# A change to a kernel

A Trainium2 kernel in raw Bass. Each change is traced through the code before it is run; then its result is given, and at the end why.

## The inputs

From the reference program:

~~~python
D_MODEL = 1024
BATCH = 1
SEQ = 256
DEPTH = 2
CHUNK = 64
Q_BLOCK = 128
EPS = 1e-6
ML_HEADS = 4
ML_HD = 256
ML_W = ML_HEADS * ML_HD
ML_CONV = 4
GLA_HEADS = 4
GLA_DK = 64
GLA_DV = 128
GLA_WK = GLA_HEADS * GLA_DK
GLA_W = GLA_HEADS * GLA_DV
GLA_RANK = 16
GLA_TAU = 16.0
DSA_HEADS = 4
DSA_HD = 128
DSA_W = DSA_HEADS * DSA_HD
IDX_HEADS = 8
IDX_DIM = 64
TOPK_MAX = 256
REL_BUCKETS = 32
REL_MAX_DIST = 128
D_MIX = ML_W + GLA_W + DSA_W
COLUMN_LAYOUT = (
    ('ml_q', ML_W), ('ml_k', ML_W), ('ml_v', ML_W), ('ml_o', ML_W), ('ml_z', ML_W),
    ('ml_i', ML_HEADS), ('ml_f', ML_HEADS),
    ('gla_q', GLA_WK), ('gla_k', GLA_WK), ('gla_v', GLA_W), ('gla_a', GLA_RANK), ('gla_r', GLA_W),
    ('dsa_q', DSA_W), ('dsa_k', DSA_W), ('dsa_v', DSA_W), ('dsa_z', DSA_W),
    ('idx_q', IDX_HEADS * IDX_DIM), ('idx_k', IDX_DIM), ('idx_w', IDX_HEADS),
)
N_IN = sum(width for _, width in COLUMN_LAYOUT)
DEPTH_2 = 1
D_FF = 2816
A_HEADS = 8
A_HEAD_DIM = 64
def setup_inputs(seed=0):
    out = dict(first_inputs(seed))
    for name, value in second_inputs(seed + 1).items():
        if name != "x":
            out[name + "_2"] = value
    return out
def setup_inputs(seed=0):
    import zlib
    import numpy as np
    out = dict(_drawn_inputs(seed))
    spreads = {}
    factors = {'ml_conv_b': 6.504,
     'ml_b_i': 64.0,
     'ml_norm_g': 4.247,
     'gla_b_a': 8.0,
     'gla_norm_g': 6.184,
     'dsa_q_g': 8.0,
     'dsa_k_g': 8.0,
     'rel_bias': 3.843,
     'ffn1_norm_2': 3.202,
     'mix_norm_2': 3.166,
     'gmlp_ln_g_2': 8.0,
     'gmlp_ln_b_2': 51.002,
     'gmlp_b_s_2': 4.285,
     'b_gate_2': 8.0,
     'ffn2_norm_2': 3.488}
    for name, (base, spread) in spreads.items():
        noise = np.random.default_rng([zlib.crc32(name.encode()), seed]).standard_normal(out[name].shape)
        drawn = base * np.exp(spread * noise) if base else spread * noise
        out[name] = jnp.asarray(drawn.astype(out[name].dtype))
    for name, factor in factors.items():
        out[name] = (out[name] * factor).astype(out[name].dtype)
    return out
~~~

## The kernel

This version passes the check below. Parts that the changes do not touch are left out, as marked.

~~~python
from contextlib import ExitStack
import numpy as np
import concourse.bass as bass
from concourse import mybir
F32 = mybir.dt.float32
F32R = mybir.dt.float32r
I32 = mybir.dt.int32
ALU = mybir.AluOpType
ACT = mybir.ActivationFunctionType
AX_X = mybir.AxisListType.X
P = 128
D = 1024
T = 256
# ... lines 14 to 16 left out
RAW = 5
RING = 5
SLOT = 1024
R_IK, R_IQ, R_DQ, R_DK, R_GQ, R_GK, R_GV, R_DV = 1, 2, 6, 8, 10, 12, 14, 16
R_MQ, R_MV, R_DZ, R_GR, R_MO, R_MZ, R_END = 18, 34, 38, 42, 46, 54, 62
DQ_SLOT = 6
MQ_SLOT = 26
GATED = R_END - R_DZ
# ... lines 25 to 30 left out
FFN_SLOTS = 3 * FFN_TILES
MIX_IN_SLOTS, GATE_SLOTS, BRANCH_SLOTS, MIX_OUT_SLOTS = 20, 16, 8, 8
FFN1_AT = LAYERS * LAYER_SLOTS
MIX_AT = FFN1_AT + FFN_SLOTS
BRANCH_AT = MIX_AT + MIX_IN_SLOTS + GATE_SLOTS
# ... lines 36 to 58 left out
def on_vector(p):
    if p < 0:
        return p in (-RING, -RING + 1)
    if p < LAYER_SLOTS:
        if p == 8:
# ... lines 64 to 74 stand in the diff
C_SEL = C_LEV + (LEVELS - 1) * P
C_CAUS = C_SEL + 4 * P
C_END = C_CAUS + 3 * P
HOT = 384
YS = 4
V_G, V_MG, V_GG, V_DQ, V_DK, V_GAINS = 0, 8, 16, 20, 21, 22
V_CW, V_CB, V_GB, V_BI, V_BF, V_WA = 22, 86, 102, 104, 105, 106
# ... lines 82 to 84 left out
NEG = -1e30
BARRED, TAKEN = -1e38, -3e38
# ... lines 87 to 98 left out
def build(nc, d, out):
    ctx = ExitStack()
    with ctx:
        def sb(name, shape, dt=F32):
            return ctx.enter_context(nc.sbuf_tensor(name, shape, dt))
        def sem(name):
            return ctx.enter_context(nc.semaphore(name))
        raw = sb("raw", [P, RAW, SLOT])
        ring = sb("ring", [P, RING, 2, SLOT], F32R)
        const = sb("const", [P, C_END])
# ... lines 109 to 118 left out
        rms = sb("rms", [P, 1024])
# ... lines 120 to 122 left out
        score = sb("score", [P, 384])
        top8 = sb("top8", [P, 16])
        kf = sb("kf", [P, 16])
        qf = sb("qf", [P, 16])
# ... lines 127 to 133 stand in the diff
        gb = sb("gb", [P, 2, T])
        gs = sb("gs", [P, 3, 512])
        qke = sb("qke", [P, 2, 2, 2, T])
        gat = sb("gat", [P, 1536])
        gv = sb("gv", [P, 2, 512])
        ca = sb("ca", [P, 2, T])
        ex = sb("ex", [P, 4, T])
        mq = sb("mq", [P, 8, T])
# ... lines 142 to 144 left out
        rden = sb("rden", [P, T])
# ... lines 146 to 160 left out
        relu4 = lg[:, :, :].rearrange("p a t -> p (a t)").rearrange("p (h n) -> p h n", h=4)
# ... lines 162 to 166 left out
        hot = emr[0:64, :, :].rearrange("p a t -> p (a t)")[:, 0:HOT]
        hot_r = ys[0:64, 2, :, :].rearrange("p a t -> p (a t)")[:, 0:HOT]
        rb_r, rb_hi = ys[0:64, 3, 0, 0:4], ys[0:64, 3, 0, 8:12]
        rows_r = ys[0:64, 0, :, :].rearrange("p a t -> p (a t)")
        dtok = y[:, 0:8, :].rearrange("p a t -> p (a t)").rearrange("p (r n) -> p r n", r=4)
# ... lines 172 to 177 stand in the diff
        ident = const[:, C_ID:C_ID + P]
        ones = const[:, C_ONE:C_ONE + P]
        tri = const[:, C_TRI:C_TRI + P]
        names = """g_in const_in par_in par2_in rb_in bias_ps bias_sb bias_out bias_in pads hi y_hi y_lo x_f x_hi b_hi b_lo rest_in tap
        dve_steps act_steps pool_steps slots_used evac gated
# ... lines 183 to 189 stand in the diff
        S = {n: sem(n) for n in names}
        slot_in = [sem(f"slot_in{s}") for s in range(RAW)]
        lo = [sem(f"lo{s}") for s in range(RAW)]
# ... lines 193 to 197 left out
        def _(sp):
            def fetch(g, slot):
                p = g % LAYER_SLOTS
                if g < FFN1_AT and DQ_SLOT <= p < DQ_SLOT + 8:
                    first, q = slot - (p - DQ_SLOT) % 4, (p - DQ_SLOT) % 4
                    src = d["w"][first:first + 4, :, 2 * P * q:2 * P * (q + 1)].rearrange("j p n -> p j n")
                    sp.dma_start(raw[:, g % RAW, :].rearrange("p (j n) -> p j n", j=4), src)\
                        .then_inc(slot_in[g % RAW], 16)
                else:
                    sp.dma_start(raw[:, g % RAW, :], d["w"][slot]).then_inc(slot_in[g % RAW], 16)
# ... lines 208 to 216 left out
            sp.dma_start(const[:, C_LEV:], d["const"][:, C_LEV:]).then_inc(S["rest_in"], 16)
# ... lines 218 to 226 left out
            for g in range(RAW, TOTAL_SLOTS):
                sp.wait_ge(lo[g % RAW], g // RAW)
# ... lines 229 to 239 left out
        def _(pool):
            def split(p, reg=0, per=0):
# ... lines 242 to 251 stand in the diff
            pool.wait_ge(S["rb_in"], 64)
            pool.tensor_copy(hot_r, hot)
            pool.tensor_copy(rb_hi, rb[:])
            pool.tensor_copy(rb_r[0:32, :], rb[0:32, :]).then_inc(S["bias_r"], 1)
            pool.wait_ge(S["bias_r"], 1)
            pool.tensor_tensor(rb_r[32:64, :], rb[32:64, :], rb_hi[32:64, :].bitcast(F32), ALU.subtract)\
                .then_inc(S["bias_r"], 1)
            pool.wait_ge(S["bias_r"], 2)
# ... lines 260 to 262 left out
            for it in range(LAYERS):
# ... lines 264 to 282 left out
                def clear_rows():
                    pool.wait_ge(S["slots_used"], it * LAYER_SLOTS + 1)
                    pool.memset(rows_r.bitcast(F32), 0.0).then_inc(S["rows_hi"], 1)
# ... lines 286 to 314 left out
        def _(act):
# ... lines 316 to 321 left out
            def inverse_root(n, v, r, ready, count, done):
                act.wait_ge(ready, count)
                step(act.activation(r, v, ACT.Ln))
                act.activation(r, r, ACT.Exp, scale=-0.5).then_inc(done, 1)
# ... lines 326 to 328 left out
            def split(p, reg=0, per=0):
# ... lines 330 to 332 left out
                act.wait_ge(slot_in[g % RAW], reg * (16 * per // RAW) + 16 * (g // RAW + 1))
                act.activation(ring[:, g % RING, 0, :], raw[:, g % RAW, :], ACT.Copy).then_inc(S["hi"], 1)
# ... lines 335 to 364 left out
            act.dma_start(const[:, 0:C_LEV], d["const"][:, 0:C_LEV]).then_inc(S["const_in"], 16)
            early(None, par, V_G, range(4, KT))
            act.dma_start(par[:, V_MG:], d["par"][0][:, V_MG:]).then_inc(S["par_in"], 16)
            split(-RING + 2)
            squares(0)
# ... lines 370 to 376 stand in the diff
                split(p)
            for it in range(LAYERS):
                act.wait_ge(S["par_in"], it * 16 + 16)
                def row_results():
# ... lines 381 to 384 left out
                    act.activation(iwr[0:8, :], rows[96:104, :], ACT.Copy).then_inc(S["evac"], 1)
                def early_result(r):
                    act.wait_ge(S["early"], it * EARLY + r + 1)
                    act.sem_inc(S["evac"], 1)
                def evacuate(r):
                    act.wait_ge(S["slots_used"], it * LAYER_SLOTS + slots_until(r))
                    src = ps[r % 4]
# ... lines 392 to 401 left out
                    elif r < R_MV:
                        m = r - R_MQ
                        if m >= 2:
                            act.wait_ge(S["mqk_in"], it * 16 + (m - 1))
                        ins = act.activation(ca[:, m % 2, :], src[:, 0:T], ACT.Identity,
                                             scale=par[:, V_CW + 4 * m + 3:V_CW + 4 * m + 4],
                                             bias=par[:, V_CB + m:V_CB + m + 1])
                    elif r < R_DZ:
                        m = r - R_MV
                        if m == 0:
                            act.wait_ge(S["lev_ps"], it * (LEVELS + 1) + LEVELS + 1)
# ... lines 413 to 423 stand in the diff
                    step(act.activation(gate[0:4, G_E, :], gate[0:4, G_E, :], ACT.Exp, scale=-1.0))
                    act.activation(gate[0:4, G_E, :], gate[0:4, G_E, :], ACT.Ln, bias=1.0).then_inc(S["gateln"], 1)
# ... lines 426 to 435 left out
                def forget_softplus():
                    act.wait_ge(S["gl_abs"], it + 1)
                    step(act.activation(gs[:, 1, :], gs[:, 1, :], ACT.Exp, scale=-1.0))
                    act.activation(gs[:, 1, :], gs[:, 1, :], ACT.Ln, bias=1.0).then_inc(S["gl_ln"], 1)
                def decay_top(h):
                    act.wait_ge(S["rows"], it * 4 + h + 1)
                    act.activation(emr[:, h, :], ps[6 + h % 2][:, T:2 * T], ACT.Exp, scale=-1.0).then_inc(S["emr_in"], 1)
                def decay(h):
                    act.wait_ge(S["dec_d"], it * 4 + h + 1)
                    act.activation(dec[:, h, :], dec[:, h, :], ACT.Exp, scale=-1.0).then_inc(S["dec_e"], 1)
                def level_exp(lv):
# ... lines 447 to 449 left out
                    n, half = 1 << lv, 1 << (lv - 1)
                    dst = gs[:, 2, :].rearrange("p (m n) -> p m n", n=n)
                    src = gs[:, 1, :].rearrange("p (m n) -> p m n", n=n)
# ... lines 453 to 455 left out
                def across():
                    act.wait_ge(S["lev_ps"], it * (LEVELS + 1) + LEVELS + 1)
                    for e in range(2):
                        act.activation(gax[:, e, :, :].rearrange("p a t -> p (a t)"), ps[6 + e][:, 0:T],
                                       ACT.Copy).then_inc(S["levx_ev"], 1)
                def dsa_square(w, tt):
                    if w:
                        act.wait_ge(S["evac"], it * R_END + R_DK + tt + 1)
                    else:
                        act.wait_ge(S["tokT"], it * 4 + 2)
                    for h in range(4):
                        c = 8 * w + 4 * tt + h
                        out = sqs[:, c * P:(c + 1) * P] if w else dtok[:, tt, h * P:(h + 1) * P]
                        ins = act.activation(out, dtok[:, 2 * w + tt, h * P:(h + 1) * P], ACT.Square,
                                             accum_out=kf[:, c:c + 1])
                    ins.then_inc(S["dsq"], 1)
                def dsa_across(w, c):
                    act.wait_ge(S["tokT"], it * 4 + 2 * w + c + 1)
                    dst = dqk[:, 4 * w + 2 * c:4 * w + 2 * c + 2, :].rearrange("p a t -> p (a t)")
# ... lines 475 to 478 left out
                    ins.then_inc(S["dqk_in"], 1)
                def rows_hi():
                    act.wait_ge(S["arow"], it * 3 + 3)
                    act.wait_ge(S["rows_hi"], it * 2 + 1)
                    act.activation(rows_r[0:4, :], gate[0:4, G_M:G_FM + 1, :].rearrange("p r t -> p (r t)"), ACT.Copy)\
                        .then_inc(S["rows_hi"], 1)
                def gla_square():
                    act.wait_ge(S["dl"], it * 3 + 3)
# ... lines 487 to 489 left out
                def ml_square(g):
                    act.wait_ge(S["gated"], it * GATED + (R_MO - R_DZ + 4 * g + 4))
                    act.activation(mq[:, 4 * g:4 * g + 4, :].rearrange("p a t -> p (a t)"),
# ... lines 493 to 499 stand in the diff
                    act.dma_start(par[:], d["par"][it + 1]).then_inc(S["par_in"], 16)
                def load_bias():
                    act.wait_ge(S["bias_out"], 16)
                    for u, (h0, nh, n, first) in enumerate(((0, 4, P, T - 1), (0, 2, T, P - 1), (2, 2, T, P - 1))):
                        src = bass.AP(bias_rows, h0 * P * HOT + first, [[HOT - 1, P], [P * HOT, nh], [1, n]])
                        act.dma_start(biasm[:, u, :].rearrange("p (h n) -> p h n", h=nh), src)\
                            .then_inc(S["bias_in"], 16)
                def dsa_exp(u):
                    act.wait_ge(S["dl_max"], it * 3 + u + 1)
# ... lines 509 to 516 stand in the diff
                    act.activation(pT[:, u, :], ps[4 + u % 2][:, :], ACT.Copy).then_inc(S["dT_ev"], 1)
                def dsa_out(g):
                    act.wait_ge(S["dpv"], it * 2 + g + 1)
                    act.activation(y[:, 4 + 2 * g:6 + 2 * g, :].rearrange("p a t -> p (a t)"), ps[4 + g][:, :],
                                   ACT.Copy, scale=0.5).then_inc(S["dpv_ev"], 1)
                def gla_outs():
                    act.wait_ge(S["gout"], it + 1)
                    for c in range(2):
                        act.activation(y[:, 2 * c:2 * c + 2, :].rearrange("p a t -> p (a t)"), ps[6 + c][:, :],
                                       ACT.Copy).then_inc(S["gout_ev"], 1)
                def gla_root():
                    log_and_exp()
# ... lines 529 to 535 stand in the diff
                        act.wait_ge(S["slots_used"], it * LAYER_SLOTS + (IN_SLOTS + i - YS + 1))
                    act.activation(ys[:, i % YS, 0, :], y[:, i, :], ACT.Copy).then_inc(S["y_hi"], 1)
                def ml_root(g):
                    log_and_exp()
                    inverse_root(it, var[:, 0:512], rms[:, 0:512], S["hvar"], it * 2 + g + 1, S["hrms"])
# ... lines 541 to 634 left out
            def m_evacuate(r):
                done = MIX_AT + (r + 1 if r < 8 else 12 if r < 10 else 16 if r < 12 else r + 5)
                act.wait_ge(S["slots_used"], done)
                src = ps[r % 4]
# ... lines 639 to 644 left out
                else:
                    c, dst = r - 16, mq if r < 24 else dqk
                    ins = act.activation(dst[:, c % 8, :], src[:, 0:T], ACT.Tanh, scale=0.5,
                                         bias=gains2[:, U_B + c:U_B + c + 1])
                ins.then_inc(S["evac"], 1)
# ... lines 650 to 657 stand in the diff
                if h >= 2:
                    act.wait_ge(S["a_pv"], h - 1)
                act.activation(pml[:, h % 2, :], ps[7][:, 0:384], ACT.Copy).then_inc(S["a_T_ev"], 1)
# ... lines 661 to 664 left out
            def gelu_tanh(c):
                act.wait_ge(S["ge_t"], c + 1)
                act.activation(gs[:, c % 2, :], gs[:, c % 2, :], ACT.Tanh, scale=GELU_B).then_inc(S["ge_e"], 1)
            def branch_hi(k):
# ... lines 669 to 673 left out
                act.activation(branch(k, 0), branch_in(k), ACT.Copy).then_inc(S["b_hi"], 1)
# ... lines 675 to 704 left out
            def merged(n):
# ... lines 706 to 730 left out
        def _(dve):
            step = Steps(dve, S["dve_steps"])
            tt, ts, stt = dve.tensor_tensor, dve.tensor_scalar, dve.scalar_tensor_tensor
            def flat(ap):
                return ap.rearrange("p a t -> p (a t)")
            def refine(v, r):
                step(tt(v, v, r, ALU.mult))
                step(tt(v, v, r, ALU.mult))
                step(stt(r, v, -3.0, r, ALU.add, ALU.mult))
            def mean_square(dst, src, n, done):
                ts(dst, src, 1.0 / n, EPS, ALU.mult, ALU.add).then_inc(done, 1)
# ... lines 742 to 794 left out
            def update_x(n, slots, by):
                for b in range(4):
# ... lines 797 to 800 left out
                    dst = flat(x[:, 2 * b:2 * b + 2, :])
# ... lines 802 to 820 left out
            for it in range(LAYERS):
                def rows_lo():
# ... lines 823 to 830 left out
                def evacuated(r):
                    dve.wait_ge(S["evac"], it * R_END + r + 1)
# ... lines 833 to 856 left out
                def index_sum(p):
                    for e in range(2):
                        h = 2 * p + e
                        dve.wait_ge(S["idx_relu"], it * 8 + h + 1)
                        for k, (a, b) in enumerate(((0, P), (P, 3 * P))):
                            src, w = ps[4 + e][:, a:b], iw[:, k, h:h + 1]
# ... lines 863 to 871 left out
                def forget_abs():
                    dve.wait_ge(S["gl_x"], it + 1)
                    stt(gs[:, 1, :], gs[:, 0, :], -1.0, gs[:, 0, :], ALU.mult, ALU.max).then_inc(S["gl_abs"], 1)
# ... lines 875 to 885 left out
                def top(rounds):
                    for _ in range(rounds):
                        dve.max(top8[:, 0:8], score[:, 0:P])
                        step(dve.max(top8[:, 8:16], score[:, P:3 * P]))
# ... lines 890 to 896 stand in the diff
                    ts(dec[:, h, T:3 * P], ps[6 + h % 2][:, P:T], aT[:, 1, h:h + 1], 0.0, ALU.subtract, ALU.max)\
# ... lines 898 to 915 stand in the diff
                    ref = b[:, :, :, half - 1:half].broadcast_to((P, 2, T // n, n))
                    if lv >= 3:
# ... lines 918 to 930 left out
                def level_take(lv):
                    if lv == 0:
                        dve.wait_ge(S["lev_ps"], it * (LEVELS + 1) + 1)
                    n, half = (1 << lv, (1 << lv) // 2) if lv else (P, 0)
# ... lines 935 to 937 left out
                    for e in range(2):
                        src = ps[6 + e][:, :].rearrange("p (a m n) -> p a m n", a=4, n=n)[:, :, :, half:]
                        dst = gat4[:, e, :, :].rearrange("p a (m n) -> p a m n", n=n)[:, :, :, half:]
# ... lines 941 to 950 left out
                def dsa_logit(u):
                    dve.wait_ge(S["bias_in"], it * 48 + 48)
                    dve.wait_ge(S["dl_ps"], it * 3 + u + 1)
                    nh, n = (4, P) if u == 0 else (2, T)
                    pen = score[:, 0:P] if u == 0 else score[:, P:3 * P]
                    for q in range(nh):
                        at = slice(q * n, (q + 1) * n)
                        f = q if u == 0 else 4 + 2 * (u - 1) + q
                        ins = stt(lg[:, u, at], ps[4 + u % 2][:, at], qf[:, f:f + 1], biasm[:, u, at],
                                  ALU.mult, ALU.add)
                    ins.then_inc(S["dl"], 1)
                    dve.wait_ge(S["dl"], it * 3 + u + 1)
# ... lines 963 to 970 stand in the diff
                    c = 0 if u == 0 else 2 + 2 * u
                    step(dve.reciprocal(lsum[:, c:c + nh], lsum[:, c:c + nh]))
                    L = lg[:, u, :].rearrange("p (h n) -> p h n", h=nh)
                    r = lsum[:, c:c + nh].rearrange("p (h o) -> p h o", o=1).broadcast_to((P, nh, n))
                    tt(L, L, r, ALU.mult).then_inc(S["dl_p"], 1)
# ... lines 976 to 986 left out
                def convolve(m):
                    evacuated(R_MQ + m)
                    w = par[:, V_CW + 4 * m:V_CW + 4 * m + 4]
                    dst = ca[:, m % 2, :]
# ... lines 991 to 1001 left out
                            step(ins)
                    ins.then_inc(S["conv_out"], 1)
# ... lines 1004 to 1010 stand in the diff
                    stt(pml[:, h % 2, :], ps[6][:, 0:384], 1.0 / 64, dec[:, h, :], ALU.mult, ALU.mult)\
                        .then_inc(S["mp"], 1)
# ... lines 1013 to 1023 left out
                def ml_norm(g):
                    dve.wait_ge(S["hrms"], it * 2 + g + 1)
                    refine(var[:, 0:512], rms[:, 0:512])
                    for i in range(4):
                        k = 4 * g + i
                        ins = stt(y[:, 8 + k, :], y[:, 8 + k, :], gains[:, V_MG + k:V_MG + k + 1],
                                  rms[:, i // 2 * T:(i // 2 + 1) * T], ALU.mult, ALU.mult)
                    step(ins)
                def output_gate(r):
# ... lines 1033 to 1046 stand in the diff
                jobs = {8: [(index_columns,), (index_sum, 0)], 9: [(index_sum, 1)],
# ... lines 1048 to 1055 stand in the diff
                        30: [(gla_mean,)],
                        44: [(ml_weight, 0)], 45: [(ml_weight, 1)], 46: [(ml_divide, 0)],
                        47: [(ml_weight, 2)], 48: [(ml_divide, 1), (gla_norm, 0)], 49: [(ml_weight, 3)],
# ... lines 1059 to 1064 left out
                def early_result(r):
                    dve.wait_ge(S["slots_used"], it * LAYER_SLOTS + (r + 1))
                    if r == 0:
                        times_factor(rows[0:104, :], 0, 1.0)
                    elif r < R_IQ:
                        times_factor(ik[:], r, 1.0)
                    else:
                        times_factor(iq[:, r - R_IQ, :], r % 4, 0.125)
                if it == 0:
                    dve.wait_ge(S["bias_sb"], 4)
# ... lines 1075 to 1110 left out
            def ffn(at, n, h_done, y_done, last):
# ... lines 1112 to 1115 left out
                def up(f, slot):
# ... lines 1117 to 1161 left out
                        split(p)
            ffn(FFN1_AT, 2, 0, LAYERS * OUT_SLOTS, False)
# ... lines 1164 to 1174 stand in the diff
                step(dve.reciprocal(lsum[:, c:c + 2], lsum[:, c:c + 2]))
                ts(lg[:, h % 2, 0:P], lg[:, h % 2, 0:P], lsum[:, c:c + 1], None, ALU.mult)
                ts(lg[:, h % 2, P:384], lg[:, h % 2, P:384], lsum[:, c + 1:c + 2], None, ALU.mult)\
                    .then_inc(S["a_p"], 1)
            def gelu_in(c):
                dve.wait_ge(S["evac"], LAYERS * R_END + (12 if c < 2 else 16))
                src = gv[:, c, :] if c < 2 else flat(y[:, 2 * c - 4:2 * c - 2, :])
# ... lines 1182 to 1184 left out
                tt(t, t, src, ALU.mult).then_inc(S["ge_t"], 1)
            def gelu_out(c):
                dve.wait_ge(S["ge_e"], c + 1)
                src = gv[:, c, :] if c < 2 else flat(y[:, 2 * c - 4:2 * c - 2, :])
                t = gs[:, c % 2, :]
                step(stt(src, t, 1.0, src, ALU.add, ALU.mult))
            def layer_stats():
# ... lines 1192 to 1194 left out
                for c in range(2):
                    ins = dve.bn_aggr(rden[:, 16 + 2 * c:18 + 2 * c], rden[:, 8 * c:8 * c + 6])
                step(ins)
# ... lines 1198 to 1215 stand in the diff
                b = gat4[:, 0, pr, :].rearrange("p (o i) -> p o i", o=1).broadcast_to((P, 2, P))
                dst = ps[4 + pr][:, T:2 * T]
                step(tt(dst.rearrange("p (c i) -> p c i", c=2), src, b, ALU.add))
                stt(dst, y[:, pr, :], 0.5, dst, ALU.mult, ALU.mult).then_inc(S["sg_done"], 1)
            def branch_lo(k):
                dve.wait_ge(S["b_hi"], k + 1)
                tt(branch(k, 1), branch_in(k), branch(k, 0).bitcast(F32), ALU.subtract)\
                    .then_inc(S["b_lo"], 1)
            jobs2 = {8: [(softmax, 0), (softmax, 1)], 11: [(softmax_scale, 0), (softmax_scale, 1)],
                     12: [(softmax, 2)], 14: [(softmax_scale, 2), (softmax, 3)],
# ... lines 1226 to 1234 stand in the diff
            def early_result(r):
                dve.wait_ge(S["slots_used"], MIX_AT + r + 1)
                times_factor(dqk[:, r, :], r % 4, 0.125 if r < 4 else 1.0)
# ... lines 1238 to 1242 left out
            for p in range(MIX_AT, MIX_AT + 5):
                split(p)
# ... lines 1245 to 1253 stand in the diff
                split(MIX_AT + p)
            dve.wait_ge(S["evac"], LAYERS * R_END + 32)
# ... lines 1256 to 1264 stand in the diff
                        split_y(mq[:, i, :], i % YS, y_done + i + 1)
                split(BRANCH_AT + n)
# ... lines 1267 to 1284 left out
        def _(pe):
# ... lines 1286 to 1308 left out
                tile_product(bank, 0, slot, xs_part, range(KT // 2, KT), first=False).then_inc(S["slots_used"], 1)
            def first_two(a, b, rhs, ready, b_hi, b_lo, late=False):
                def part(bank, slot, k, wp, xp, start=False, stop=False):
# ... lines 1312 to 1371 left out
            def bias_product():
                pe.wait_ge(S["bias_r"], 2)
# ... lines 1374 to 1382 left out
            for it in range(LAYERS):
                def arrived(j):
                    pe.wait_ge(lo[j % RAW], it * (LAYER_SLOTS // RAW) + (j // RAW + 1))
                def evacuated(r):
                    pe.wait_ge(S["evac"], it * R_END + r + 1)
                def bank_free(r):
# ... lines 1389 to 1395 stand in the diff
                        pe.wait_ge(S["early"], it * EARLY + r - 4 + 1)
                def index_columns():
                    evacuated(0)
# ... lines 1399 to 1410 left out
                def spread_rows(h):
                    if h == 0:
                        pe.wait_ge(S["gateT_ev"], it + 1)
                        pe.wait_ge(S["pick_in"], 1)
                        pe.wait_ge(S["rows_lo"], it + 1)
# ... lines 1416 to 1578 left out
                for p in range(IN_SLOTS):
# ... lines 1580 to 1590 left out
                    else:
                        r = done[0]
                        if r == 2:
                            arrived(p)
                            if it == 0:
                                pe.wait_ge(S["bias_sb"], 1)
                                pe.wait_ge(S["const_in"], 16)
# ... lines 1598 to 1603 stand in the diff
                            arrived(0)
                            first_two((0, 0), (1, 1), xs_part, early_ready(it),
                                      lambda: pe.wait_ge(S["hi"], it * LAYER_SLOTS + 2), lambda: arrived(1), it == 0)
# ... lines 1607 to 1615 left out
            def here(n):
                pe.wait_ge(lo[n % RAW], n // RAW + 1)
# ... lines 1618 to 1623 left out
                tile_product(3, 0, at + 3, xs_part).then_inc(S["slots_used"], 1)
# ... lines 1625 to 1633 left out
                    tile_product(2 * (f % 2), 0, slot, xs_part).then_inc(S["slots_used"], 1)
# ... lines 1635 to 1637 left out
                    tile_product(2 * (f % 2) + 1, 0, slot + 1, xs_part).then_inc(S["slots_used"], 1)
# ... lines 1639 to 1759 left out
    half, exact = 16, 8
# ... lines 1761 to 1820 left out
    both = in_tiles(np.concatenate([a["w_branch_attn_2"][0], a["w_branch_gmlp_2"][0]], 0))
# ... lines 1822 to 1841 left out
    ln = np.concatenate([a["gmlp_ln_g_2"][0], a["gmlp_ln_b_2"][0]])
# ... lines 1843 to 1856 left out
~~~

## The check

Each version is built for the chip and then run in the instruction-level simulator with its race detector on. The run must end, and the outputs must be finite and agree with the reference within bounds. A version can fail by a data race, a semaphore race, a deadlock, NaN or inf, wrong values, a read of memory that it has not written, or a refusal by the build. The simulator fills memory that was never written with NaN and refuses most reads of bytes that still belong to an earlier tile.

## Change 1, to the kernel above

~~~diff
--- before.py
+++ after.py
@@ -64,11 +64,11 @@
             return True
         if p < EARLY + 2:
             return p == 3
-        return p >= 44 and p % 3 == 0
+        return p >= 54 and p % 3 == 0
     if FFN1_AT <= p < MIX_AT or p >= FFN2_AT:
         f = p - FFN1_AT if p < MIX_AT else p - FFN2_AT
         return f % 2 == 1 and f < FFN_SLOTS - 4
-    return p % 3 == 0 and p not in range(MIX_AT, MIX_AT + 5)
+    return p % 3 == 0 and p >= MIX_AT + 9 and p != BRANCH_AT + 6
 LEVELS = 8
 C_ID, C_ONE, C_TRI = 0, P, 2 * P
 C_LEV = 3 * P
@@ -127,7 +127,7 @@
         dqk = sb("dqk", [P, 8, T])
         dv = sb("dv", [P, 2, 512])
         lg = sb("lg", [P, 3, 512])
-        lmax = sb("lmax", [P, 16])
+        lmin = sb("lmin", [P, 16])
         lsum = sb("lsum", [P, 16])
         gq = sb("gq", [P, 2, T])
         gk = sb("gk", [P, 2, T])
@@ -172,6 +172,10 @@
         ps = [ctx.enter_context(nc.psum_tensor(f"ps{b}", [P, 512], F32)) for b in range(8)]
         var_ps, rms_ps = ps[7][:, 0:T], ps[7][:, T:2 * T]
         cum_ps = ps[5][:, :].rearrange("p (c t) -> p c t", c=2)
+        def dvar_ps(w):
+            return ps[R_GK % 4 if w else R_GV % 4][:, T:T + 8]
+        def dfac_ps(w):
+            return ps[R_GK % 4 if w else R_GV % 4][:, T + 8:T + 16]
         def xn_ps(k):
             return ps[4 + k // 2][:, k % 2 * T:(k % 2 + 1) * T]
         bias_rows = nc.dram_tensor("bias_rows", [4, P, HOT], F32)
@@ -183,7 +187,7 @@
         sq ssq var0 rms0 u_hi u_lo early xs_free sq_sum rms_last last_f x_g ffn_t ffn_u x_lo gatef gateln arow gateT gateT_ev iwT iwT_ev rows dec_d dec_e dec_m emr_in
         gl_ps gl_x gl_abs gl_ln gl_cum lev_d lev_e lev_q lev_k lev_ps lev_ev levx_ev
         gout gout_ev gsq gssq gvar grms idx_ps idx_relu idx_used pen
-        dsq dvar drms k_scaled tokT dqk_in rows_hi rows_lo bias_r pick_in dl_ps dl dl_max dl_e dl_p dT dT_ev dpv dpv_ev
+        dsq dvar drms k_scaled q_fac tokT dqk_in rows_hi rows_lo bias_r pick_in dl_ps dl dl_max dl_e dl_p dT dT_ev dpv dpv_ev
         conv_out conv_e mqk_in ms mp mnum hj hsq hssq hvar hrms
         sum_out x_new ffn_e ffn_h a_ps a_max a_e a_p a_T a_T_ev a_pv a_pv_ev
         at_done wT_in wT_cut ln_in ge_t ge_e ge_done ln_v ln_r vln sg sg_done mo_e merged stored""".split()
@@ -242,10 +246,10 @@
                 g = p + RING
                 if not on_vector(p):
                     pool.wait_ge(S["hi"], reg * per + (g + 1))
-                    for a in range(0, SLOT, SLOT // 2):
-                        half = slice(a, a + SLOT // 2)
-                        last = pool.tensor_tensor(ring[:, g % RING, 1, half], raw[:, g % RAW, half],
-                                                  ring[:, g % RING, 0, half].bitcast(F32), ALU.subtract)
+                    for a in range(0, SLOT, SLOT // 4):
+                        part = slice(a, a + SLOT // 4)
+                        last = pool.tensor_tensor(ring[:, g % RING, 1, part], raw[:, g % RAW, part],
+                                                  ring[:, g % RING, 0, part].bitcast(F32), ALU.subtract)
                     last.then_inc(lo[g % RAW], 1)
             pool.memset(ke[:, :, :, :].rearrange("p b a t -> p (b a t)"), 0.0).then_inc(S["pads"], 1)
             pool.memset(pick[:, :, :].rearrange("p h n -> p (h n)").bitcast(F32), 0.0).then_inc(S["pads"], 1)
@@ -370,7 +374,7 @@
             split(-RING + 3)
             for h in range(4):
                 act.wait_ge(S["bias_ps"], h + 1)
-                act.activation(relu4[:, h, :], ps[4 + h][:, 0:HOT], ACT.Copy).then_inc(S["bias_sb"], 1)
+                act.activation(relu4[:, h, :], ps[4 + h][:, 0:HOT], ACT.Copy, scale=-1.0).then_inc(S["bias_sb"], 1)
             act.wait_ge(S["bias_sb"], 4)
             act.dma_start(bias_rows.ap().rearrange("h p n -> p h n"), relu4).then_inc(S["bias_out"], 16)
             for p in range(-RING + 4, 0):
@@ -413,11 +417,13 @@
                         ins = act.activation(mv[:, m % 2, m // 2 * 512:(m // 2 + 1) * 512], src[:, :], ACT.Copy)
                     else:
                         m = r - R_DZ
-                        if m >= 4:
-                            act.wait_ge(S["gated"], it * GATED + m - 3)
+                        if R_MO <= r < R_MZ:
+                            dst = src[:, T:2 * T]
                         else:
-                            act.wait_ge(S["mqk_in"], it * 16 + 16)
-                        ins = act.activation(ex[:, m % 4, :], src[:, 0:T], ACT.Tanh, scale=0.5)
+                            dst = ex[:, m % 4, :]
+                            if m >= 4:
+                                act.wait_ge(S["gated"], it * GATED + m - 3)
+                        ins = act.activation(dst, src[:, 0:T], ACT.Tanh, scale=0.5)
                     ins.then_inc(S["evac"], 1)
                 def gate_softplus():
                     act.wait_ge(S["gatef"], it + 1)
@@ -493,7 +499,7 @@
                                    y[:, 8 + 4 * g:12 + 4 * g, :].rearrange("p a t -> p (a t)"), ACT.Square)\
                         .then_inc(S["hsq"], 1)
                 def dsa_root(w):
-                    inverse_root(it, kf[:, 8 * w:8 * w + 8], qf[:, 8 * w:8 * w + 8], S["dvar"], it * 2 + 2 - w,
+                    inverse_root(it, dvar_ps(w), qf[:, 8 * w:8 * w + 8], S["dvar"], it * 2 + 2 - w,
                                  S["drms"])
                 def load_parameters():
                     act.wait_ge(S["mqk_in"], it * 16 + 16)
@@ -509,8 +515,8 @@
                     for q in range(4 if u == 0 else 2):
                         n = P if u == 0 else T
                         c = q if u == 0 else 2 + 2 * u + q
-                        ins = act.activation(lg[:, u, q * n:(q + 1) * n], lg[:, u, q * n:(q + 1) * n], ACT.Exp,
-                                             bias=lmax[:, c:c + 1], accum_out=lsum[:, c:c + 1])
+                        ins = act.activation(lg[:, u, q * n:(q + 1) * n], lg[:, u, q * n:(q + 1) * n], ACT.Exp, scale=-1.0,
+                                             bias=lmin[:, c:c + 1], accum_out=lsum[:, c:c + 1])
                     ins.then_inc(S["dl_e"], 1)
                 def dsa_turned(u):
                     act.wait_ge(S["dT"], it * 3 + u + 1)
@@ -529,7 +535,8 @@
                     inverse_root(it, var[:, :], rms[:, :], S["gvar"], it + 1, S["grms"])
                 def silu_tanh(m):
                     act.wait_ge(S["conv_out"], it * 16 + m + 1)
-                    act.activation(ex[:, m % 4, :], ca[:, m % 2, :], ACT.Tanh, scale=0.5).then_inc(S["conv_e"], 1)
+                    act.activation(ps[(R_MQ + m) % 4][:, T:2 * T], ca[:, m % 2, :], ACT.Tanh, scale=0.5)\
+                        .then_inc(S["conv_e"], 1)
                 def y_tile(i):
                     act.wait_ge(S["gated"], it * GATED + (i + 5 if i < 4 else i - 3 if i < 8 else i + 9))
                     if i >= YS:
@@ -650,8 +657,8 @@
             def softmax_exp(h):
                 act.wait_ge(S["a_max"], h + 1)
                 for a, b, c in ((0, P, 2 * (h % 2)), (P, 3 * P, 2 * (h % 2) + 1)):
-                    ins = act.activation(lg[:, h % 2, a:b], lg[:, h % 2, a:b], ACT.Exp,
-                                         bias=lmax[:, c:c + 1], accum_out=lsum[:, c:c + 1])
+                    ins = act.activation(lg[:, h % 2, a:b], lg[:, h % 2, a:b], ACT.Exp, scale=-1.0,
+                                         bias=lmin[:, c:c + 1], accum_out=lsum[:, c:c + 1])
                 ins.then_inc(S["a_e"], 1)
             def turned(h):
                 act.wait_ge(S["a_T"], h + 1)
@@ -890,7 +897,7 @@
                         dve.match_replace(score[:, 0:P], top8[:, 0:8], score[:, 0:P], TAKEN)
                         step(dve.match_replace(score[:, P:3 * P], top8[:, 8:16], score[:, P:3 * P], TAKEN))
                 def penalty():
-                    step(ts(score[:], score[:], (BARRED + TAKEN) / 2, NEG, ALU.is_gt, ALU.mult))
+                    step(ts(score[:], score[:], (BARRED + TAKEN) / 2, -NEG, ALU.is_gt, ALU.mult))
                 def decay(h):
                     dve.wait_ge(S["emr_in"], it * 4 + h + 1)
                     ts(dec[:, h, 0:T], ps[6 + h % 2][:, 0:T], aT[:, 0, h:h + 1], 0.0, ALU.subtract, ALU.max)
@@ -898,18 +905,21 @@
                         .then_inc(S["dec_d"], 1)
                 def dsa_mean(w):
                     dve.wait_ge(S["dsq"], it * 4 + 4 - 2 * w)
-                    v = kf[:, 8 * w:8 * w + 8]
-                    mean_square(v, v, P, S["dvar"])
+                    evacuated(R_GK if w else R_GV)
+                    mean_square(dvar_ps(w), kf[:, 8 * w:8 * w + 8], P, S["dvar"])
                 def dsa_factors(w):
                     dve.wait_ge(S["drms"], it * 2 + 2 - w)
-                    r = qf[:, 8 * w:8 * w + 8]
-                    refine(kf[:, 8 * w:8 * w + 8], r)
+                    r, v, rp = qf[:, 8 * w:8 * w + 8], dvar_ps(w), dfac_ps(w)
+                    step(tt(v, v, r, ALU.mult))
+                    step(tt(v, v, r, ALU.mult))
+                    step(stt(rp, v, -3.0, r, ALU.add, ALU.mult))
                     if w:
                         k = dtok[:, 2:4, :].rearrange("p a (h n) -> p (a h) n", h=4)
-                        tt(k, k, r.rearrange("p (h o) -> p h o", o=1).broadcast_to((P, 8, P)), ALU.mult)\
+                        tt(k, k, rp.rearrange("p (h o) -> p h o", o=1).broadcast_to((P, 8, P)), ALU.mult)\
                             .then_inc(S["k_scaled"], 1)
                     else:
-                        step(ts(r, r, -0.5 * float(P) ** -0.5, None, ALU.mult))
+                        ts(r, rp, 0.5 * float(P) ** -0.5, None, ALU.mult).then_inc(S["q_fac"], 1)
+                        dve.wait_ge(S["q_fac"], it + 1)
                 def level_distance(lv):
                     n, half = 1 << lv, 1 << (lv - 1)
                     b = gb[:, :, :].rearrange("p c (m n) -> p c m n", n=n)
@@ -963,8 +973,7 @@
                     L = lg[:, u, :].rearrange("p (h n) -> p h n", h=nh)
                     step(tt(L, L, pen.rearrange("p (o n) -> p o n", o=1).broadcast_to((P, nh, n)), ALU.add))
                     c = 0 if u == 0 else 2 + 2 * u
-                    step(dve.tensor_reduce(lmax[:, c:c + nh], L, AX_X, ALU.max))
-                    ts(lmax[:, c:c + nh], lmax[:, c:c + nh], -1.0, None, ALU.mult).then_inc(S["dl_max"], 1)
+                    dve.tensor_reduce(lmin[:, c:c + nh], L, AX_X, ALU.min).then_inc(S["dl_max"], 1)
                 def dsa_scale(u):
                     dve.wait_ge(S["dl_e"], it * 3 + u + 1)
                     nh, n = (4, P) if u == 0 else (2, T)
@@ -1004,7 +1013,7 @@
                 def conv_silu(m):
                     dve.wait_ge(S["conv_e"], it * 16 + m + 1)
                     dst = mq[:, m, :] if m < 8 else mk[:, m - 8, :]
-                    stt(dst, ex[:, m % 4, :], 1.0, ca[:, m % 2, :], ALU.add, ALU.mult).then_inc(S["mqk_in"], 1)
+                    stt(dst, ps[(R_MQ + m) % 4][:, T:2 * T], 1.0, ca[:, m % 2, :], ALU.add, ALU.mult).then_inc(S["mqk_in"], 1)
                 def ml_weight(h):
                     dve.wait_ge(S["ms"], it * 4 + h + 1)
                     dve.wait_ge(S["dec_m"], it * 4 + h + 1)
@@ -1033,14 +1042,14 @@
                     evacuated(r)
                     if r == R_DZ:
                         dve.wait_ge(S["dpv_ev"], it * 2 + 2)
-                    e = ex[:, (r - R_DZ) % 4, :]
+                    e, up = ex[:, (r - R_DZ) % 4, :], ps[r % 4][:, T:2 * T]
                     if R_MO <= r < R_MZ:
                         i = 8 + r - R_MO
-                        ins = stt(y[:, i, :], e, 1.0, y[:, i, :], ALU.add, ALU.mult)
+                        ins = stt(y[:, i, :], up, 1.0, y[:, i, :], ALU.add, ALU.mult)
                     else:
                         i = 4 + r - R_DZ if r < R_GR else r - R_GR if r < R_MO else 8 + r - R_MZ
-                        step(stt(e, e, 1.0, ps[r % 4][:, 0:T], ALU.add, ALU.mult))
-                        ins = tt(y[:, i, :], y[:, i, :], e, ALU.mult)
+                        step(stt(up, e, 1.0, ps[r % 4][:, 0:T], ALU.add, ALU.mult))
+                        ins = tt(y[:, i, :], y[:, i, :], up, ALU.mult)
                     ins.then_inc(S["gated"], 1)
                 def y_tile(i):
                     split_y(y[:, i, :], i % YS, it * OUT_SLOTS + (i + 1))
@@ -1048,8 +1057,8 @@
                         10: [(forget_abs,), (rows_lo,), (index_sum, 2)],
                         11: [(gate_columns,), (index_sum, 3), (bar,)], 12: [(forget_scan,), (layer_gains,)],
                         13: [(decay, 0), (top, 1)], 14: [(decay, 1), (top, 1)],
-                        15: [(decay, 2), (top, 1)], 16: [(decay, 3), (level_distance, 1), (top, 1), (dsa_mean, 1)],
-                        17: [(top, 1)], 18: [(dsa_factors, 1), (top, 1)], 19: [(top, 1)],
+                        15: [(decay, 2), (top, 1)], 16: [(decay, 3), (level_distance, 1), (top, 1)],
+                        17: [(dsa_mean, 1), (top, 1)], 18: [(dsa_factors, 1), (top, 1)], 19: [(top, 1)],
                         20: [(top, 1)], 22: [(dsa_mean, 0), (penalty,)], 23: [(dsa_factors, 0)],
                         24: [(dsa_logit, 0)], 25: [(dsa_logit, 1)], 26: [(dsa_scale, 0)],
                         27: [(dsa_scale, 1), (dsa_logit, 2)], 29: [(dsa_scale, 2)],
@@ -1164,11 +1173,10 @@
             def softmax(h):
                 dve.wait_ge(S["a_ps"], h + 1)
                 L = lg[:, h % 2, 0:384]
-                step(tt(L, ps[4 + h % 2][:, 0:384], const[:, C_CAUS:C_CAUS + 384], ALU.add))
+                step(stt(L, ps[4 + h % 2][:, 0:384], -1.0, const[:, C_CAUS:C_CAUS + 384], ALU.mult, ALU.subtract))
                 c = 2 * (h % 2)
-                dve.tensor_reduce(lmax[:, c:c + 1], L[:, 0:P], AX_X, ALU.max)
-                step(dve.tensor_reduce(lmax[:, c + 1:c + 2], L[:, P:384], AX_X, ALU.max))
-                ts(lmax[:, c:c + 2], lmax[:, c:c + 2], -1.0, None, ALU.mult).then_inc(S["a_max"], 1)
+                dve.tensor_reduce(lmin[:, c:c + 1], L[:, 0:P], AX_X, ALU.min)
+                dve.tensor_reduce(lmin[:, c + 1:c + 2], L[:, P:384], AX_X, ALU.min).then_inc(S["a_max"], 1)
             def softmax_scale(h):
                 dve.wait_ge(S["a_e"], h + 1)
                 c = 2 * (h % 2)
@@ -1198,18 +1206,18 @@
                 for c in range(2):
                     ins = ts(var[:, 2 + c:3 + c], rden[:, 17 + 2 * c:18 + 2 * c], 0.25, EPS, ALU.mult, ALU.add)
                 ins.then_inc(S["ln_v"], 1)
-            def layer_norm():
+            def layer_factor():
                 dve.wait_ge(S["ln_r"], 1)
                 step(dve.reciprocal(rms[:, 0:2], rms[:, 0:2]))
                 refine(var[:, 2:4], rms[:, 0:2])
                 step(ts(rms[:, 0:2], rms[:, 0:2], -0.25, None, ALU.mult))
+            def layer_norm(c):
                 dve.wait_ge(S["ln_in"], 32)
                 ln = qe[:, :, :, :].rearrange("p a b t -> p (a b t)")
-                for c in range(2):
-                    step(ts(gv[:, c, :], gv[:, c, :], rden[:, 16 + 2 * c:17 + 2 * c], rms[:, c:c + 1],
-                            ALU.subtract, ALU.mult))
-                    step(tt(gv[:, c, :], gv[:, c, :], ln[:, 0:512], ALU.mult))
-                    tt(gv[:, c, :], gv[:, c, :], ln[:, 512:1024], ALU.add).then_inc(S["vln"], 1)
+                step(ts(gv[:, c, :], gv[:, c, :], rden[:, 16 + 2 * c:17 + 2 * c], rms[:, c:c + 1],
+                        ALU.subtract, ALU.mult))
+                step(tt(gv[:, c, :], gv[:, c, :], ln[:, 0:512], ALU.mult))
+                tt(gv[:, c, :], gv[:, c, :], ln[:, 512:1024], ALU.add).then_inc(S["vln"], 1)
             def spatial(pr):
                 dve.wait_ge(S["sg"], pr + 1)
                 src = ps[4 + pr][:, 0:T].rearrange("p (c i) -> p c i", c=2)
@@ -1226,9 +1234,9 @@
                      16: [(softmax_scale, 3), (softmax, 4), (gelu_in, 0), (gelu_in, 1)],
                      18: [(softmax_scale, 4), (softmax, 5), (gelu_out, 0)],
                      20: [(softmax_scale, 5), (softmax, 6), (gelu_out, 1), (layer_stats,)],
-                     22: [(softmax_scale, 6), (softmax, 7)],
+                     22: [(softmax_scale, 6), (softmax, 7), (layer_factor,)], 23: [(layer_norm, 0)],
                      24: [(softmax_scale, 7), (gelu_in, 2)], 25: [(gelu_in, 3), (gelu_out, 2)],
-                     26: [(gelu_out, 3), (layer_norm,)],
+                     26: [(layer_norm, 1), (gelu_out, 3)],
                      30: [(spatial, 0), (spatial, 1)], 32: [(spatial, 2), (spatial, 3)]}
             for k, p in enumerate((17, 21, 25, 28, 35, 35, 35, 35)):
                 jobs2.setdefault(p, []).append((branch_lo, k))
@@ -1245,9 +1253,9 @@
             for r in range(4, 7):
                 early_result(r)
             norm_lo(LAYERS, gains2, U_MIX)
+            early_result(7)
             for p in range(MIX_AT + 5, MIX_AT + M_EARLY):
                 split(p)
-            early_result(7)
             for p in range(M_EARLY, MIX_IN_SLOTS + GATE_SLOTS):
                 for job, *which in jobs2.get(p, ()):
                     job(*which)
@@ -1256,9 +1264,10 @@
             y_done = LAYERS * OUT_SLOTS + FFN_TILES
             def merge(n):
                 dve.wait_ge(S["slots_used"], BRANCH_AT + n + 1)
-                stt(mq[:, n, :], mq[:, n, :], 1.0, ps[n % 4][:, 0:T], ALU.add, ALU.mult)
-                step(stt(dqk[:, n, :], dqk[:, n, :], 1.0, ps[n % 4][:, T:2 * T], ALU.add, ALU.mult))
-                tt(mq[:, n, :], mq[:, n, :], dqk[:, n, :], ALU.add).then_inc(S["merged"], 1)
+                a, g = ps[n % 4][:, 0:T], ps[n % 4][:, T:2 * T]
+                stt(dqk[:, n, :], dqk[:, n, :], 1.0, g, ALU.add, ALU.mult)
+                step(stt(a, mq[:, n, :], 1.0, a, ALU.add, ALU.mult))
+                tt(mq[:, n, :], a, dqk[:, n, :], ALU.add).then_inc(S["merged"], 1)
             for n in range(KT):
                 if n == KT - 1:
                     for i in range(YS):
@@ -1389,7 +1398,7 @@
                     if r - 4 >= R_DZ:
                         pe.wait_ge(S["gated"], it * GATED + r - 4 - R_DZ + 1)
                     elif R_MQ <= r - 4 < R_MV:
-                        pe.wait_ge(S["conv_out"], it * 16 + r - 4 - R_MQ + 1)
+                        pe.wait_ge(S["mqk_in"], it * 16 + r - 4 - R_MQ + 1)
                     elif r - 4 >= EARLY:
                         evacuated(r - 4)
                     elif r >= 4:
@@ -1598,6 +1607,8 @@
                             around_squares(2, p, it)
                         elif r > 1:
                             bank_free(r)
+                            if r == R_MQ:
+                                pe.wait_ge(S["q_fac"], it + 1)
                             arrived(p)
                             tile_product(r % 4, 0, p, xs_part, freed=(r == EARLY - 1)).then_inc(S["slots_used"], 1)
                         if r == 1:
~~~

### Trace

1. Hunks in order.
- `on_vector`: layer threshold 44 to 54; mix slots only from `MIX_AT + 9`, without `BRANCH_AT + 6`.
- `lmax` becomes `lmin`, same shape.
- `dvar_ps`/`dfac_ps`: columns T..T+15 of bank 12 % 4 = 0 (w=1) or 14 % 4 = 2 (w=0).
- New semaphore `q_fac`.
- Pool low-part split in four pieces.
- Bias rows copied with scale -1.
- Gate tanh: MO goes to `src[:, T:2 * T]`, the others to `ex`; the `mqk_in` wait goes.
- `dsa_root` reads PSUM.
- Both exps use scale -1 and `lmin`.
- `silu_tanh`/`conv_silu` use the upper half of bank (18+m) % 4.
- `penalty` positive; `dsa_mean`, `dsa_factors` in PSUM; `tensor_reduce` min.
- `output_gate` uses `up`; `dsa_mean(1)` moves from job 16 to 17.
- `softmax` negated; `layer_norm` split; `early_result(7)` earlier; `merge` through PSUM.
- PE: `mqk_in` replaces `conv_out` in `bank_free`; wait on `q_fac` at `r == R_MQ`.

2. Splits. Does each slot still get exactly one `lo` increment? Pool works on `if not on_vector(p)`; the changed set is one predicate. Increments of one `lo[s]` by Pool and Vector stay apart because the next fetch into that raw slot waits `lo[g % RAW]`, `g // RAW`. The four Pool pieces cover 0..1023 in 256s and the increment hangs on the last piece; each core runs its pieces in order and an instruction completes only when all cores have, so the last completion covers the earlier ones. Vector's own split body is left out.

3. Sign of the DSA logits. Before: q factor -0.5·P^-0.5·r. Now +0.5, so the product term is negated. `biasm` arrives through `bias_rows`, now negated by `scale=-1.0`. `penalty` yields `-NEG` = +1e30 where it was -1e30. All three addends flip, so `L` is -logit; min(L) = -max(logit), and exp(-L + lmin) = exp(logit - max). `k` keeps the same factor, only stored in `rp`. The values agree.

4. Mix softmax: `(ps * -1) - CAUS` = -(ps + CAUS). Two reduces follow, the second with `a_max`. Is the first covered? Vector is a strict FIFO whose next operation starts only after the pipe drains, so the second increment stands behind the first write. Reuse of `lmin` at h+2: `softmax_scale(0)` at job 11 waits `a_e`, and `softmax(2)` is job 12. Ordered.

5. `dvar_ps(1)`, bank 0. `dsa_mean(1)` at job 17 waits `evacuated(R_GK)`, evac 13, so the r=12 product has been read out. `mean_square` writes T..T+7, `dvar` wakes ScalarE's Ln, `drms` returns, and `dsa_factors(1)` works in bank 0. Operands: `tt(v, v, r)`, `stt(rp, v, -3.0, r)`, `tt(k, k, rp)` each have one PSUM tensor input, with `r` in `qf` SBUF; legal by the Trainium skill's PSUM page. Next user of bank 0 is r=16 (DV, 512 wide), from about slot 22. `bank_free(16)` only takes `evacuated(12)`. What orders PE after `dsa_factors(1)`? The `tt` ends in `k_scaled`, and the k transposes that feed `tokT` 3 and 4 must follow it; `dsa_logit(0)` at Vector job 24 needs their `dl_ps`. The PE lines that place that wait are left out, so whether it precedes r=16 cannot be read; job 18 against slot 22 suits it. This stays an open risk, not a finding.

6. `dvar_ps(0)`, bank 2. Job 22 waits `evacuated(R_GV)`, evac 15; r=14 fills all 512 columns, already copied out. The next user is r=18, and PE there waits `q_fac`, `it + 1`. `q_fac` rises on the last read of `rp`; the ScalarE read lies earlier through `drms`. One increment per layer gives 1, then 2. Could the wait lock up? Vector reaches `dsa_factors(0)` at job 23 and needs `dsq` and evac 15, from slots up to 21; PE waits only at slot 26. No cycle in the printed lines.

7. Silu, bank (18+m) % 4. m=0: bank 2. ScalarE reads columns 0..T into `ca`, Vector convolves, `conv_out` 1, ScalarE writes T..2T, `conv_e` 1, Vector reads it, `mqk_in` 1. PE r=22 waits `mqk_in` 1. Middle m=7, r=25, bank 1: r=29 waits 8. Last m=15, r=33, bank 1: r=37 waits 16. While ScalarE writes bank 2, Vector's next `convolve` reads bank 3: no conflict. Does the stronger PE wait close a loop? Evacuation of m already waits `mqk_in` m-1, so `conv_silu(m)` precedes the result m+2; it needs nothing from r=m+22. The loop does not close. `stt` has one PSUM input and `ca` in SBUF.

8. Gates. DZ m=0..3 write `ex[0..3]` without a wait. Silu no longer touches `ex`; in layer 1 the previous readers are m=20..23, and `y_tile` at i=15 had ScalarE wait `gated` 24. GR m=4 waits 1. MZ m=16 waits 13, well past the last reader m=4. MO m=8..15 write the upper half of their own bank after reading the lower; PE r+4 waits `gated` r. MV r=34..37 is followed by r=38..41 under `evacuated(r - 4)`. In `output_gate`, `stt(up, e, 1.0, ps)` is stepped before `tt(y, y, up)`, one PSUM input each. MO reads `up`, written by ScalarE before `evacuated(r)`.

9. `layer_factor` at job 22 waits `ln_r`, formerly at 26; `layer_stats` at job 20 raises `ln_v`. ScalarE's place for the root is left out; if it lay behind slot 24 a deadlock could follow, but nothing printed shows it. The middle users (softmax, gelu 2 and 3) touch `lg`, `lmin`, `gs`, `y`, not `rms`, `rden` 16..19 or `gv`. `vln` still counts c=0, then c=1.

10. `early_result(7)` needs slot `MIX_AT+7`, split at p=`MIX_AT+2`, already past; the move frees nothing that it needs. `merge`: each `stt` has one PSUM input; `a` is rewritten under a step, then read with `dqk`, written one operation earlier and so complete. `merged` follows the last PSUM read.

11. Weighing. No fault follows from printed lines. The riskiest new access is the DSA scratch in banks 0 and 2; bank 2 is closed by `pe.wait_ge(S["q_fac"], it + 1)`, bank 0 leans on `k_scaled` in unseen order. A failure, if any, would most likely be a race in bank 0, then a deadlock at `ln_r`. The forecast is a pass.

Verdict before the run: it passes the check (chance of passing: 77 in 100).

### Result

The version passed the check. It also gave the right result on a Trainium2 chip.

## Why change 1 passed

A near version failed with a data race:

~~~text
PsumBankConflict: PSUM bank conflict (core 0): DVE WRITE(ps0) and the earlier PE WRITE(ps0) both use PSUM bank 0, partitions 0-31, and nothing orders them: the earlier instruction is PE instruction #353 and engine DVE is only synchronized with PE instructions through #329.
Prior Instruction I-7551 :  PE Matmult out=[dt.float32@ps0_set:[[512, 128], [1, 256]]] in=[dt.float32r@xs_set+3584:[[4096, 128], [1, 256]], dt.float32r@ring_set+3968:[[10240, 128], [1, 128]]] start_tensor_calc=False stop_tensor_calc=True tile_size=(128, 128) tile_position=(0, 0)  update:S[slots_used]++1
[cut]
~~~

From that version to this one (the hunks that bear on the fault; 3 others are left out):

~~~diff
--- before.py
+++ after.py
@@ -174,7 +174,7 @@
         cum_ps = ps[5][:, :].rearrange("p (c t) -> p c t", c=2)
         def dvar_ps(w):
-            return ps[R_DK % 4 if w else R_GV % 4][:, T:T + 8]
+            return ps[R_GK % 4 if w else R_GV % 4][:, T:T + 8]
         def dfac_ps(w):
-            return ps[R_DK % 4 if w else R_GV % 4][:, T + 8:T + 16]
+            return ps[R_GK % 4 if w else R_GV % 4][:, T + 8:T + 16]
         def xn_ps(k):
             return ps[4 + k // 2][:, k % 2 * T:(k % 2 + 1) * T]
@@ -906,6 +906,5 @@
                 def dsa_mean(w):
                     dve.wait_ge(S["dsq"], it * 4 + 4 - 2 * w)
-                    if w == 0:
-                        evacuated(R_GV)
+                    evacuated(R_GK if w else R_GV)
                     mean_square(dvar_ps(w), kf[:, 8 * w:8 * w + 8], P, S["dvar"])
                 def dsa_factors(w):
@@ -1058,6 +1058,6 @@
                         11: [(gate_columns,), (index_sum, 3), (bar,)], 12: [(forget_scan,), (layer_gains,)],
                         13: [(decay, 0), (top, 1)], 14: [(decay, 1), (top, 1)],
-                        15: [(decay, 2), (top, 1)], 16: [(decay, 3), (level_distance, 1), (top, 1), (dsa_mean, 1)],
-                        17: [(top, 1)], 18: [(dsa_factors, 1), (top, 1)], 19: [(top, 1)],
+                        15: [(decay, 2), (top, 1)], 16: [(decay, 3), (level_distance, 1), (top, 1)],
+                        17: [(dsa_mean, 1), (top, 1)], 18: [(dsa_factors, 1), (top, 1)], 19: [(top, 1)],
                         20: [(top, 1)], 22: [(dsa_mean, 0), (penalty,)], 23: [(dsa_factors, 0)],
                         24: [(dsa_logit, 0)], 25: [(dsa_logit, 1)], 26: [(dsa_scale, 0)],
~~~

The place where the near version broke is the DSA scratch in bank 0. `dsa_mean(1)` writes columns T..T+7 of a bank that PE also fills. Now `evacuated(R_GK if w else R_GV)` makes Vector wait for evac 13 in layer 0, so result 12 is already read out.

The near version lacked this wait for w=1. It waited only for `dsq`, which ScalarE raises once the DSA k results (8 and 9) are out. PE may then write result 12 into bank 0. Its message fits: PE #353 writes ps0, 256 columns wide, and Vector is synchronized only through #329. Ring offset 3968 = 2048 + 1024 + 896 means ring slot 1, low part, last tile, which fits slot 16 and so result 12. The Vector instruction is likely `mean_square`; the message does not name it.

The renamed bank index changes nothing, since 8 % 4 = 12 % 4 = 0. What differs is the wait, and the job moved from 16 to 17.

The rule is in the message, and the Trainium skill's PSUM page agrees: engines must be ordered per bank and quadrant, even on disjoint columns. Which lines order the later result 16 after `dsa_factors(1)` is not printed.

The trace in hindsight. Step 5 decided it: `evacuated(R_GK)`, evac 13, keeps Vector's scratch off result 12's product.

Step 4 is false in "next operation starts only after the pipe drains": the Trainium skill's VectorE page says an operation that is not held starts earlier, and that the drain does not make data visible.

Steps 5 and 9 rested on left-out lines: PE's order between `k_scaled` and result 16, and ScalarE's place for the root before `ln_r`. The detector run shows no race in bank 0 and no deadlock at `ln_r`. The chip run adds only a right result.

The final ranking looked at result 16, whereas the near version failed earlier, on result 12.

To carry over. When scratch values move into spare columns of a PSUM bank that PE refills in rotation, find which result PE may be writing there at that job, and check for a wait on that result's evacuation, not on an earlier one's.
